# A change to a kernel

A Trainium2 kernel in Tile. Each change is traced through the code before it is run; then its result is given, and at the end why.

## The reference

~~~python
import math
import jax, jax.numpy as jnp
from jax import lax
import numpy as np
D_MODEL = 2048
BATCH = 1
SEQ = 256
DEPTH = 1
N_MEM = 256
BRANCH_W = 1024
N_BRANCH = 3
CHUNK = 128
SG_GROUPS = 8
SG_GROUP_W = BRANCH_W // SG_GROUPS
SSM_GROUP_W = 16
SSM_GROUPS = BRANCH_W // SSM_GROUP_W
SSM_STATE = 64
XA_HEADS = 4
XA_HEAD_DIM = BRANCH_W // XA_HEADS
N_IN = 7 * BRANCH_W + N_BRANCH * D_MODEL
EPS = 1e-6
DT_MIN = 1e-3
DT_MAX = 1e-1
EIG_CLIP = 1e-4
kernel_name = 'hybrid_sg_s5_memxattn_trunk'
def rms_norm(x, g):
    xf = x.astype(jnp.float32)
    y = xf * lax.rsqrt(jnp.mean(xf * xf, axis=-1, keepdims=True) + EPS)
    return (y * g.astype(jnp.float32)).astype(x.dtype)
def layer_norm(x, g, b):
    xf = x.astype(jnp.float32)
    mu = jnp.mean(xf, axis=-1, keepdims=True)
    xc = xf - mu
    y = xc * lax.rsqrt(jnp.mean(xc * xc, axis=-1, keepdims=True) + EPS)
    return (y * g.astype(jnp.float32) + b.astype(jnp.float32)).astype(x.dtype)
def spatial_gating(u, v, ln_g, ln_b, w_s, b_s):
    bsz, seq, _ = v.shape
    n_chunks = seq // CHUNK
    vn = layer_norm(v, ln_g, ln_b).reshape(bsz, n_chunks, CHUNK, SG_GROUPS, SG_GROUP_W)
    causal = jnp.tril(jnp.ones((CHUNK, CHUNK), dtype=bool))
    w = jnp.where(causal[None], w_s, 0).astype(vn.dtype)
    z = jnp.einsum('gts,bcsgd->bctgd', w, vn) + b_s.T[None, None, :, :, None].astype(vn.dtype)
    return u * z.reshape(bsz, seq, BRANCH_W)
def s5_branch(u, a_re, a_im, log_dt, b_re, b_im, c_re, c_im, d, glu_w, glu_b):
    bsz, seq, _ = u.shape
    f32 = jnp.float32
    uf = u.astype(f32).reshape(bsz, seq, SSM_GROUPS, SSM_GROUP_W)
    lam = lax.complex(jnp.minimum(a_re.astype(f32), -EIG_CLIP), a_im.astype(f32))
    dt = jnp.exp(log_dt.astype(f32))[:, None]
    lam_bar = jnp.exp(lam * dt)
    b_mat = lax.complex(b_re.astype(f32), b_im.astype(f32))
    b_bar = ((lam_bar - 1) / lam)[:, :, None] * b_mat
    c_mat = lax.complex(c_re.astype(f32), c_im.astype(f32))
    bu = jnp.einsum('bsgh,gph->bsgp', uf.astype(jnp.complex64), b_bar)
    a_el = jnp.broadcast_to(lam_bar, bu.shape)
    def combine(left, right):
        a_l, s_l = left
        a_r, s_r = right
        return a_r * a_l, a_r * s_l + s_r
    _, states = lax.associative_scan(combine, (a_el, bu), axis=1)
    y = jnp.einsum('bsgp,ghp->bsgh', states, c_mat).real + d.astype(f32) * uf
    y = jax.nn.gelu(y.reshape(bsz, seq, BRANCH_W)).astype(u.dtype)
    return y * jax.nn.sigmoid(y @ glu_w + glu_b)
def memory_cross_attention(q, mem_n, w_k, w_v):
    bsz, seq, _ = q.shape
    n_mem = mem_n.shape[1]
    qh = q.reshape(bsz, seq, XA_HEADS, XA_HEAD_DIM)
    k = (mem_n @ w_k).reshape(bsz, n_mem, XA_HEADS, XA_HEAD_DIM)
    v = (mem_n @ w_v).reshape(bsz, n_mem, XA_HEADS, XA_HEAD_DIM)
    scores = jnp.einsum('bshd,bmhd->bhsm', qh, k).astype(jnp.float32) * (XA_HEAD_DIM ** -0.5)
    p = jax.nn.softmax(scores, axis=-1).astype(v.dtype)
    o = jnp.einsum('bhsm,bmhd->bshd', p, v)
    return o.reshape(bsz, seq, BRANCH_W)
def hybrid_layer(x, mem, pre_g, post_g, mem_g, w_in, sg_ln_g, sg_ln_b, sg_w, sg_b,
                 a_re, a_im, log_dt, b_re, b_im, c_re, c_im, d, glu_w, glu_b,
                 xa_wk, xa_wv, w_branch, w_out):
    bsz, seq, _ = x.shape
    h = rms_norm(x, pre_g)
    proj = h @ w_in
    splits = [BRANCH_W * i for i in range(1, 8)]
    a_u, a_v, a_g, b_x, b_g, x_q, x_g, gate_logits = jnp.split(proj, splits, axis=-1)
    y_a = spatial_gating(a_u, a_v, sg_ln_g, sg_ln_b, sg_w, sg_b) * jax.nn.silu(a_g)
    y_b = s5_branch(b_x, a_re, a_im, log_dt, b_re, b_im, c_re, c_im, d, glu_w, glu_b) * jax.nn.silu(b_g)
    y_x = memory_cross_attention(x_q, rms_norm(mem, mem_g), xa_wk, xa_wv) * jax.nn.silu(x_g)
    ys = jnp.stack([y_a, y_b, y_x], axis=2)
    branch = jnp.einsum('bsnc,ncd->bsnd', ys, w_branch)
    gates = jax.nn.sigmoid(gate_logits.reshape(bsz, seq, N_BRANCH, D_MODEL))
    merged = jnp.sum(gates * branch, axis=2)
    out = merged @ w_out
    return x + rms_norm(out, post_g)
def setup_inputs(seed: int = 0) -> dict:
    key = jax.random.key(seed)
    ks = jax.random.split(key, 26)
    f32 = jnp.float32
    def nrm(k, shape, scale):
        return jax.random.normal(k, shape, f32) * scale
    L, D, W = DEPTH, D_MODEL, BRANCH_W
    G, H, P = SSM_GROUPS, SSM_GROUP_W, SSM_STATE
    x = nrm(ks[0], (BATCH, SEQ, D), 1.0)
    mem = nrm(ks[1], (BATCH, N_MEM, D), 1.0)
    pre_norm_g = 1.0 + nrm(ks[2], (L, D), 0.05)
    post_norm_g = 1.0 + nrm(ks[3], (L, D), 0.05)
    mem_norm_g = 1.0 + nrm(ks[4], (L, D), 0.05)
    w_in = nrm(ks[5], (L, D, N_IN), D ** -0.5)
    sg_ln_g = 1.0 + nrm(ks[6], (L, W), 0.05)
    sg_ln_b = nrm(ks[7], (L, W), 0.01)
    sg_w = nrm(ks[8], (L, SG_GROUPS, CHUNK, CHUNK), 0.5 * CHUNK ** -0.5)
    sg_b = 1.0 + nrm(ks[9], (L, SG_GROUPS, CHUNK), 0.1)
    ssm_a_re = -0.5 + nrm(ks[10], (L, G, P), 0.01)
    ssm_a_im = jnp.broadcast_to(math.pi * jnp.arange(P, dtype=f32), (L, G, P))
    ssm_log_dt = jax.random.uniform(ks[11], (L, G), f32, math.log(DT_MIN), math.log(DT_MAX))
    ssm_b_re = nrm(ks[12], (L, G, P, H), (2 * H) ** -0.5)
    ssm_b_im = nrm(ks[13], (L, G, P, H), (2 * H) ** -0.5)
    ssm_c_re = nrm(ks[14], (L, G, H, P), P ** -0.5)
    ssm_c_im = nrm(ks[15], (L, G, H, P), P ** -0.5)
    ssm_d = nrm(ks[16], (L, G, H), 0.5)
    glu_w = nrm(ks[17], (L, W, W), W ** -0.5)
    glu_b = nrm(ks[18], (L, W), 0.01)
    xa_wk = nrm(ks[19], (L, D, W), D ** -0.5)
    xa_wv = nrm(ks[20], (L, D, W), D ** -0.5)
    w_branch = nrm(ks[21], (L, N_BRANCH, W, D), W ** -0.5)
    w_out = nrm(ks[22], (L, D, D), D ** -0.5)
    return {'x': x, 'mem': mem, 'pre_norm_g': pre_norm_g, 'post_norm_g': post_norm_g,
            'mem_norm_g': mem_norm_g, 'w_in': w_in, 'sg_ln_g': sg_ln_g, 'sg_ln_b': sg_ln_b,
            'sg_w': sg_w, 'sg_b': sg_b, 'ssm_a_re': ssm_a_re, 'ssm_a_im': ssm_a_im,
            'ssm_log_dt': ssm_log_dt, 'ssm_b_re': ssm_b_re, 'ssm_b_im': ssm_b_im,
            'ssm_c_re': ssm_c_re, 'ssm_c_im': ssm_c_im, 'ssm_d': ssm_d, 'glu_w': glu_w,
            'glu_b': glu_b, 'xa_wk': xa_wk, 'xa_wv': xa_wv, 'w_branch': w_branch, 'w_out': w_out}
def reference(x, mem, pre_norm_g, post_norm_g, mem_norm_g, w_in, sg_ln_g, sg_ln_b, sg_w, sg_b,
              ssm_a_re, ssm_a_im, ssm_log_dt, ssm_b_re, ssm_b_im, ssm_c_re, ssm_c_im, ssm_d,
              glu_w, glu_b, xa_wk, xa_wv, w_branch, w_out):
    for l in range(DEPTH):
        x = hybrid_layer(x, mem, pre_norm_g[l], post_norm_g[l], mem_norm_g[l], w_in[l],
                         sg_ln_g[l], sg_ln_b[l], sg_w[l], sg_b[l],
                         ssm_a_re[l], ssm_a_im[l], ssm_log_dt[l], ssm_b_re[l], ssm_b_im[l],
                         ssm_c_re[l], ssm_c_im[l], ssm_d[l], glu_w[l], glu_b[l],
                         xa_wk[l], xa_wv[l], w_branch[l], w_out[l])
    return x
_drawn_inputs = setup_inputs
def setup_inputs(seed=0):
    import zlib
    import numpy as np
    out = dict(_drawn_inputs(seed))
    spreads = {}
    factors = {'mem_norm_g': 8.0,
     'sg_ln_g': 29.974,
     'sg_ln_b': 200.0,
     'ssm_a_re': 64.0,
     'ssm_a_im': 30.184,
     'ssm_log_dt': 30.504,
     'ssm_b_re': 41.464,
     'ssm_b_im': 41.36,
     'ssm_c_re': 41.208,
     'ssm_c_im': 41.704,
     'glu_w': 26.779,
     'glu_b': 200.0,
     'sg_b': 5.263,
     'ssm_d': 3.41}
    for name, (base, spread) in spreads.items():
        noise = np.random.default_rng([zlib.crc32(name.encode()), seed]).standard_normal(out[name].shape)
        drawn = base * np.exp(spread * noise) if base else spread * noise
        out[name] = __import__('jax').numpy.asarray(drawn.astype(out[name].dtype))
    for name, factor in factors.items():
        out[name] = (out[name] * factor).astype(out[name].dtype)
    return out
~~~

## The kernel

This version passes the check below. Parts that the changes do not touch are left out, as marked.

~~~python
import math
from contextlib import ExitStack
import concourse.bass as bass
import concourse.tile as tile
from concourse import mybir
from concourse.masks import make_identity
from concourse._compat import with_exitstack
F32 = mybir.dt.float32
F32R = mybir.dt.float32r
I32 = mybir.dt.int32
AF = mybir.ActivationFunctionType
ALU = mybir.AluOpType
AX = mybir.AxisListType
PSUM = bass.MemoryType.PSUM
P = 128
D = 2048
T = 256
W = 1024
NQ = 32
EPS = 1e-6
EIG_CLIP = 1e-4
LOG2E = 1.4426950408889634
LN2_HI = 0.693359375
LN2_LO = -2.12194440054690583e-4
INV2PI = 1.0 / (2.0 * math.pi)
PI2_1 = 6.28125
PI2_2 = 0.0019340515136718750
PI2_3 = 2.0 * math.pi - PI2_1 - PI2_2
RND = 12582912.0
AHEAD = 250
BEHIND = 0
RT = (0.5,0.8,0.3,0.7,0.1,0.6,1.35)
GELU_S = 2.0 * math.sqrt(2.0 / math.pi)
GELU_C = 0.044715
@with_exitstack
def trunk(ctx: ExitStack, tc: tile.TileContext, I, out):
    nc = tc.nc
    v, a, g, pe = nc.vector, nc.scalar, nc.gpsimd, nc.tensor
    const = ctx.enter_context(tc.tile_pool(name="const", bufs=1))
    big = ctx.enter_context(tc.tile_pool(name="big", bufs=1))
    rawp = ctx.enter_context(tc.tile_pool(name="rawp", bufs=3))
    hip = ctx.enter_context(tc.tile_pool(name="hip", bufs=3))
    wk = ctx.enter_context(tc.tile_pool(name="wk", bufs=2))
    s5p = ctx.enter_context(tc.tile_pool(name="s5p", bufs=2))
    s5c = ctx.enter_context(tc.tile_pool(name="s5c", bufs=1))
    accp = ctx.enter_context(tc.tile_pool(name="accp", bufs=2, space=PSUM))
    bup = ctx.enter_context(tc.tile_pool(name="bup", bufs=2, space=PSUM))
    yp = ctx.enter_context(tc.tile_pool(name="yp", bufs=1, space=PSUM))
    miscp = ctx.enter_context(tc.tile_pool(name="miscp", bufs=1, space=PSUM))
    n_ = [0]
    def nm(s):
        n_[0] += 1
        return f"{s}_{n_[0]}"
    def slot(tag, shape, dt=F32):
        return big.tile(shape, dt, tag=tag, name=nm(tag))
    def small(shape, dt=F32):
        s = nm("sm")
        return const.tile(shape, dt, tag=s, name=s)
    def load(src):
        t = rawp.tile([P, 2048], F32, tag="raw", name=nm("raw"))
        nc.sync.dma_start(out=t, in_=src)
        return t
    def split(src):
        hi = hip.tile([P, 1024], F32R, tag="hi", name=nm("hi"))
        lo = hip.tile([P, 1024], F32R, tag="lo", name=nm("lo"))
        with tc.high_priority(offset=AHEAD):
            split_to(hi, lo, src)
        return hi, lo
    def split_to(hi, lo, src):
        a.copy(out=hi, in_=src)
        v.tensor_tensor(out=lo, in0=src, in1=hi.bitcast(F32), op=ALU.subtract)
    def rsqrt(src, n):
        y = small([P, n])
        t = small([P, n])
        h = small([P, n])
        v.tensor_scalar(out=y.bitcast(I32), in0=src.bitcast(I32), scalar1=1, scalar2=None,
                        op0=ALU.arith_shift_right)
        v.tensor_scalar(out=y.bitcast(I32), in0=y.bitcast(I32), scalar1=-1.0, scalar2=float(0x5F3759DF),
                        op0=ALU.mult, op1=ALU.add)
        v.tensor_scalar(out=h, in0=src, scalar1=-0.5, scalar2=None, op0=ALU.mult)
        for _ in range(3):
            v.tensor_tensor(out=t, in0=y, in1=y, op=ALU.mult)
# ... lines 83 to 85 left out
    def acc_tile():
        return accp.tile([P, 2, 512], F32, tag="acc", name=nm("acc"))
    warm = const.tile([P, 1], F32, name="warm")
    g.memset(warm, 0.0)
    a.activation(out=warm, in_=warm, func=AF.Sigmoid)
    vecs = const.tile([P, 16 + 16 + 8 + 8], F32, name="vecs")
    nc.scalar.dma_start(out=vecs, in_=I["vecs"])
    g_pre, g_mem, d_s5, glu_b = vecs[:, 0:16], vecs[:, 16:32], vecs[:, 32:40], vecs[:, 40:48]
    def norm_split(src, gv, dst, k0):
        for k in range(len(dst)):
            kk = k0 + k
            r = src[:, k * T:(k + 1) * T]
            a.activation(out=dst[k][:, 0], in_=r, func=AF.Copy, scale=gv[:, kk:kk + 1])
            v.scalar_tensor_tensor(out=dst[k][:, 1], in0=r, scalar=gv[:, kk:kk + 1],
                                   in1=dst[k][:, 0].bitcast(F32), op0=ALU.mult, op1=ALU.subtract)
    def cm_mm(ps, wh, wl, hl, first, last):
        if not first:
            pe.matmul(ps[:, 0:T], lhsT=wl, rhs=hl[:, 0], start=False, stop=False)
        pe.matmul(ps, lhsT=wh, rhs=hl.rearrange("p h t -> p (h t)"), start=first, stop=last)
        if first:
            pe.matmul(ps[:, 0:T], lhsT=wl, rhs=hl[:, 0], start=False, stop=False)
    def tm_mm(ps, wh, wl, hl, ts_, first, last):
        pe.matmul(ps, lhsT=hl[:, 0, ts_], rhs=wh, start=first, stop=False)
        pe.matmul(ps, lhsT=hl[:, 0, ts_], rhs=wl, start=False, stop=False)
        pe.matmul(ps, lhsT=hl[:, 1, ts_], rhs=wh, start=False, stop=last)
    bg = [iter(()), 0.0, []]
    def bg_next(_):
        n = 0
        while True:
            c = next(bg[0], None)
            if c is None:
                print("left", n)
                return n
            n += 1
    def pump(credit):
        with tc.high_priority(offset=-BEHIND):
            pump_(credit)
    def pump_(credit):
        bg[1] += credit
        for gen in list(bg[2]):
            while True:
                c = next(gen, "end")
                if c == "end":
                    bg[2].remove(gen)
                    break
                if c is None:
                    break
                bg[1] -= c
        while bg[1] > 0:
            c = next(bg[0], None)
            if c is None:
                bg[1] = 0.0
                return
            bg[1] -= c
    rate = {"cm": 0.62, "tm": RT[6]}
    def cm_block(ps, raw, hl):
        for hf in range(2):
            wh, wl = split(raw[:, hf * 1024:(hf + 1) * 1024])
            for k in range(8):
                kk = hf * 8 + k
                cm_mm(ps, wh[:, k * P:(k + 1) * P], wl[:, k * P:(k + 1) * P], hl[kk], kk == 0, kk == 15)
            pump(rate["cm"])
    def tm_quarter(acc, raw, hl, kq, nk):
        for hf in range(2):
            wh, wl = split(raw[:, hf * 1024:(hf + 1) * 1024])
            for k in range(2):
                kk = kq * 4 + hf * 2 + k
                sl = slice(k * 512, (k + 1) * 512)
                for tb in range(2):
                    tm_mm(acc[tb], wh[:, sl], wl[:, sl], hl[kk], slice(tb * P, (tb + 1) * P), kk == 0, kk == nk - 1)
            pump(rate["tm"])
    def fold(ps, bc):
        t = wk.tile([P, 2, T], F32, tag="w0", name=nm("f"))
        a.copy(out=t, in_=ps[:, :, T:2 * T])
        v.tensor_tensor(out=t, in0=ps[:, :, 0:T], in1=t, op=ALU.add)
        return t
    def cm_pairs(src, nblk, hl, evac):
        for bp in range(nblk // 2):
            ps = acc_tile()
            for b in range(2):
                cm_block(ps[:, b], load(src[2 * bp + b]), hl)
            evac(bp, ps)
    xhl = [const.tile([P, 2, T], F32R, name=f"x{k}") for k in range(16)]
    u = slot("U", [P, 8, T])
    acc0 = [acc_tile(), acc_tile()]
    for pc in range(8):
        raw = rawp.tile([P, 2, 768], F32, tag="raw", name=nm("st"), padded_shape=[P, 2, 1024])
        wh = hip.tile([P, 2, 512], F32R, tag="hi", name=nm("hi"))
        wl = hip.tile([P, 2, 512], F32R, tag="lo", name=nm("lo"))
        parts = [slice(0, 1), slice(1, 2)] if pc == 0 else [slice(0, 2)]
        for q in parts:
            nc.sync.dma_start(out=raw[:, q], in_=I["start"][pc][:, q])
        for q in parts:
            for k in range(q.start, q.stop):
                norm_split(raw[:, k, 0:T], g_pre, xhl[2 * pc + k:2 * pc + k + 1], 2 * pc + k)
            split_to(wh[:, q], wl[:, q], raw[:, q, T:768])
            for k in range(q.start, q.stop):
                for b in range(4):
                    ws = slice(b * P, (b + 1) * P)
                    kk = 2 * pc + k
                    cm_mm(acc0[b // 2][:, b % 2], wh[:, k, ws], wl[:, k, ws], xhl[kk], kk == 0, kk == 15)
    ident = const.tile([P, P], F32, name="ident")
    make_identity(nc, ident)
    sp = const.tile([P, 3, NQ], F32, name="sp")
    Cin = [s5p.tile([P, NQ, 16], F32, tag="E", name=nm("Cin")) for _ in range(2)]
    def rms_sq(src):
        ss = small([P, 2])
        r = load(src)
        for hf in range(2):
            rr = r[:, hf * 1024:(hf + 1) * 1024]
            a.activation(out=rr, in_=rr, func=AF.Square, accum_out=ss[:, hf:hf + 1])
        return ss
    nrm = {}
    def rms_row(key, sss, targets):
        ss = small([P, 2])
        for tb in range(2):
            v.tensor_tensor(out=ss[:, tb:tb + 1], in0=sss[tb][:, 0:1], in1=sss[tb][:, 1:2], op=ALU.add)
        ms = small([P, 2])
        v.tensor_scalar(out=ms, in0=ss, scalar1=1.0 / D, scalar2=EPS, op0=ALU.mult, op1=ALU.add)
        yield 0.3
        yield None
        rstd = rsqrt(ms, 2)
        yield 0.8
        yield None
        ones = wk.tile([P, P], F32, tag="w1", name=nm("ones"), padded_shape=[P, 512])
        g.memset(ones, 1.0)
        dg = wk.tile([P, T], F32, tag="w1", name=nm("dg"), padded_shape=[P, 512])
        for tb in range(2):
# ... lines 214 to 217 left out
        ps = miscp.tile([P, 512], F32, tag="misc", name=nm("bc"))
        for tb in range(2):
            ts_ = slice(tb * P, (tb + 1) * P)
            pe.matmul(ps[:, ts_], lhsT=ones, rhs=dg[:, ts_], start=True, stop=True)
        bc = const.tile([P, 1, T], F32, name=f"bc_{key}")
        yield None
# ... lines 224 to 226 left out
        for t, m in targets:
            for i in range(4):
# ... lines 229 to 231 left out
                yield None
            nrm[m] = True
    def mul_to(dst, t, bc):
        v.tensor_tensor(out=dst, in0=t, in1=bc, op=ALU.mult)
    mh = [slot(f"H{i}", [P, 4, 2, T], F32R) for i in range(4)]
    mhl = [mh[k // 4][:, k % 4] for k in range(16)]
    def mem_half(hf):
        r = load(I["memT"][:, hf])
        with tc.high_priority(offset=AHEAD):
            norm_split(r, g_mem, mhl[hf * 8:hf * 8 + 8], hf * 8)
    def fold_u(d, ps):
        a.copy(out=d, in_=ps[..., T:2 * T])
        v.tensor_tensor(out=d, in0=ps[..., 0:T], in1=d, op=ALU.add)
    b45 = [bup.tile([P, 512], F32, tag="bu", name=f"bx{i}") for i in (4, 5)]
# ... lines 246 to 249 left out
    ps = acc_tile()
# ... lines 251 to 258 left out
    cbt = s5c.tile([P, NQ, 2, 32], F32, tag="cb", name="cb")
    g.memset(cbt, 0.0)
    NB = 16
    base = s5c.tile([P, NQ, 2, NB], F32, name="ebase")
    s5r = const.tile([P, NQ], F32, name="s5r")
    pwr = const.tile([P, 8, 2, NQ], F32, name="pwr")
    def tsc(o, i, s1, s2, o0, o1=ALU.bypass):
        v.tensor_scalar(out=o, in0=i, scalar1=s1, scalar2=s2, op0=o0, op1=o1)
    def tt(o, i0, i1, op):
        v.tensor_tensor(out=o, in0=i0, in1=i1, op=op)
    def stt(o, i0, s, i1, o0, o1):
        v.scalar_tensor_tensor(out=o, in0=i0, scalar=s, in1=i1, op0=o0, op1=o1)
    def s5_tables():
        cnt = [0]
        tS = [s5p.tile([P, 16, NQ], F32, tag="s", name=nm("tS"), bufs=4) for _ in range(3)]
        def st():
            cnt[0] += 1
            return tS[(cnt[0] - 1) // 16][:, (cnt[0] - 1) % 16, :]
# ... lines 277 to 335 left out
        cs = st()
# ... lines 337 to 362 left out
        t4 = [s5p.tile([P, NQ, 16], F32, tag="P1", name=nm("t4")) for _ in range(2)]
        q1 = [s5p.tile([P, NQ, NB], F32, tag="P2", name=nm("q1")) for _ in range(2)]
# ... lines 365 to 382 left out
        for lv in range(8):
            m = 1 << lv
            if m < NB:
                cr = pwr[:, lv, 0].unsqueeze(2).broadcast_to([P, NQ, m])
                ci = pwr[:, lv, 1].unsqueeze(2).broadcast_to([P, NQ, m])
                A, B = q1[0][:, :, 0:m], q1[1][:, :, 0:m]
# ... lines 389 to 404 left out
    def s5_load(q):
        rw = s5p.tile([P, 2, P], F32, tag="rw", name=nm("sb"))
        g.dma_start(out=rw, in_=I["s5b"][q])
        return rw
    def s5_prep(q, rw, hl):
        j = q % 4
        B4 = s5p.tile([P, 2, P], F32R, tag="B4", name=nm("B4"))
        U4 = s5p.tile([P, T], F32R, tag="U4", name=nm("U4"))
        if j == 0:
            hl = s5p.tile([P, 2, T], F32R, tag="uhl", name=nm("uhl"), bufs=1)
# ... lines 415 to 423 left out
    def e_start(q):
        E = s5p.tile([P, 2, T], F32, tag="E", name=nm("E"))
        a.copy(out=E[:, :, 0:NB], in_=base[:, q])
        return E
    def e_level(E, q, lv):
        m = 1 << lv
        cr, ci = pwr[:, lv, 0, q:q + 1], pwr[:, lv, 1, q:q + 1]
        t = wk.tile([P, 2, m], F32, tag="w2", name=nm("t"), padded_shape=[P, 2, P])
        a.activation(out=t, in_=E[:, :, 0:m], func=AF.Copy, scale=ci)
        stt(E[:, 0, m:2 * m], E[:, 0, 0:m], cr, t[:, 1, :], ALU.mult, ALU.subtract)
        stt(E[:, 1, m:2 * m], E[:, 1, 0:m], cr, t[:, 0, :], ALU.mult, ALU.add)
        return 0.13 + 2 * m * 0.00104
    def bu_mm(B4, U4):
        bu = bup.tile([P, 2, T], F32, tag="bu", name=nm("bu"))
        for ri in range(2):
            pe.matmul(bu[:, ri, :], lhsT=B4[:, ri, :], rhs=U4, start=True, stop=True)
        return bu
    def s5_main():
        yield from s5_tables()
        while "u" not in nrm:
            yield None
        B4, U4, hl = yield from s5_prep(0, s5_load(0), None)
        rw = s5_load(1)
        E = e_start(0)
        for lv in range(4, 8):
            yield e_level(E, 0, lv)
        bu = bu_mm(B4, U4)
        B4, U4, hl = yield from s5_prep(1, rw, hl)
        rw = s5_load(2)
        ss = []
        pend = None
        for q in range(NQ):
            nE = e_start(q + 1) if q + 1 < NQ else None
            Er = E[:, 0:1, :].broadcast_to([P, 2, T])
            Ei = E[:, 1:2, :].broadcast_to([P, 2, T])
            p1 = s5p.tile([P, 2, T], F32, tag="P1", name=nm("p1"))
            p2 = s5p.tile([P, 2, T], F32, tag="P2", name=nm("p2"))
            if nE is not None:
                yield e_level(nE, q + 1, 4)
            tt(p1, bu, Er, ALU.mult)
            tt(p2, bu, Ei, ALU.mult)
            yield 1.2
            if nE is not None:
                yield e_level(nE, q + 1, 5)
            tt(p1[:, 0], p1[:, 0], p2[:, 1], ALU.add)
            tt(p1[:, 1], p1[:, 1], p2[:, 0], ALU.subtract)
            yield 0.7
            nbu = bu_mm(B4, U4) if q + 1 < NQ else None
            if q + 2 < NQ:
                B4, U4, hl = yield from s5_prep(q + 2, rw, hl)
# ... lines 474 to 478 left out
            yield 1.2
            if pend is not None:
                yield from s5_gelu(*pend)
                pend = None
            if nE is not None:
                yield e_level(nE, q + 1, 6)
            tt(p1, p2, Er, ALU.mult)
            tt(p2, p2, Ei, ALU.mult)
            yield 1.2
            s = s5p.tile([P, 2, T], F32, tag="s", name=nm("s"), bufs=4)
            tt(s[:, 0], p1[:, 0], p2[:, 1], ALU.subtract)
            tt(s[:, 1], p1[:, 1], p2[:, 0], ALU.add)
            yield 0.7
            if nE is not None:
                yield e_level(nE, q + 1, 7)
            ss.append(s)
            if q % 4 == 3:
                cb = q // 4
                ps = yp.tile([P, T], F32, tag="y", name=nm("y"), padded_shape=[P, 512])
                for ri in range(2):
                    for j in range(4):
                        pe.matmul(ps[32 * j:32 * j + 32, :], lhsT=cbt[:, cb * 4 + j, ri, :], rhs=ss[j][:, ri, :],
                                  start=ri == 0, stop=ri == 1, tile_position=(0, 32 * j))
                pend = (cb, ps)
                ss = []
            E, bu = nE, nbu
        yield from s5_gelu(*pend)
    def s5_gelu(cb, ps):
        y = u[:, cb, :]
        stt(y, y, d_s5[:, cb:cb + 1], ps, ALU.mult, ALU.add)
        t = wk.tile([P, T], F32, tag="w2", name=nm("gl"))
        a.activation(out=t, in_=y, func=AF.Square)
        yield 0.35
        tsc(t, t, GELU_C, 1.0, ALU.mult, ALU.add)
        tt(t, t, y, ALU.mult)
        a.activation(out=t, in_=t, func=AF.Sigmoid, scale=GELU_S)
        yield 0.5
        tt(y, y, t, ALU.mult)
        yield 0.35
    qT = slot("X0", [P, 8, T])
    bg[0] = s5_main()
    ssx, ssm = [], []
    def evac_q(bp, ps):
        fold_u(qT[:, 2 * bp:2 * bp + 2, :], ps)
        if bp < 2:
            mem_half(bp)
        else:
            ssx.append(rms_sq(I["x"][bp - 2]))
        if bp == 3:
            bg[2].append(rms_row("x", ssx, ((u, "u"), (qT, "q"))))
    rate["cm"] = RT[0]
    cm_pairs(I["w_xq"], 8, xhl, evac_q)
    rate["cm"] = RT[1]
    kT = slot("M0", [P, 8, T])
    vv = slot("M1", [P, 2, W])
    def evac_k(bp, ps):
        fold_u(kT[:, 2 * bp:2 * bp + 2, :], ps)
        if bp < 2:
            ssm.append(rms_sq(I["mem"][bp]))
        if bp == 3:
            bg[2].append(rms_row("m", ssm, ((kT, "k"),)))
    def tm_rows(src, hl, dst, key):
        for n in range(2):
            acc = acc_tile()
            for kq in range(4):
                tm_quarter([acc[:, 0], acc[:, 1]], load(src[n, kq]), hl, kq, 16)
            for tb in range(2):
                a.activation(out=dst[:, tb, n * 512:(n + 1) * 512], in_=acc[:, tb], func=AF.Copy,
                             scale=nrm[key][0][:, tb:tb + 1])
    cm_pairs(I["wk"], 8, mhl, evac_k)
    tm_rows(I["wv"], mhl, vv, "m")
    rstd_x, rx2 = nrm["x"]
    sx = slot("H0", [P, 8, T])
    def silu(ps, d):
        mul_to(d, fold(ps, rx2), rx2)
        t = wk.tile([P, 2, T], F32, tag="w0", name=nm("sl"))
        a.activation(out=t, in_=d, func=AF.Sigmoid)
        v.tensor_tensor(out=d, in0=d, in1=t, op=ALU.mult)
    yX = [slot("H2", [P, 4, 2, T], F32R), slot("H3", [P, 4, 2, T], F32R)]
    pT = slot("H1", [P, 4, 2, T])
    def attn_scores(h):
        sc = miscp.tile([P, 2, T], F32, tag="misc", name=nm("sc"))
# ... lines 561 to 568 left out
        p = wk.tile([P, 2, T], F32, tag="w1", name=nm("p"))
# ... lines 570 to 576 left out
    def attn_t(h, p):
        tp = miscp.tile([P, 2, T], F32, tag="misc", name=nm("tp"))
        for mb in range(2):
            for qb in range(2):
                pe.transpose(tp[:, mb, qb * P:(qb + 1) * P], p[:, qb, mb * P:(mb + 1) * P], ident)
        a.copy(out=pT[:, h], in_=tp)
    def attn_out(h):
        po = miscp.tile([P, 2, T], F32, tag="misc", name=nm("po"))
        for c in range(2):
            for mb in range(2):
                pe.matmul(po[:, c, :], lhsT=vv[:, mb, (2 * h + c) * P:(2 * h + c + 1) * P], rhs=pT[:, h, mb, :],
                          start=mb == 0, stop=mb == 1)
        t = wk.tile([P, 2, T], F32, tag="w0", name=nm("o"))
        v.tensor_tensor(out=t, in0=po, in1=sx[:, 2 * h:2 * h + 2, :], op=ALU.mult)
        d = yX[h // 2][:, 2 * (h % 2):2 * (h % 2) + 2]
        split_to(d[:, :, 0], d[:, :, 1], t)
    prob = {}
    def evac_xg(bp, ps):
        silu(ps, sx[:, 2 * bp:2 * bp + 2, :])
        prob[bp] = attn_scores(bp)
        if bp:
            attn_t(bp - 1, prob[bp - 1])
# ... lines 599 to 601 left out
    def hls(tiles):
        return [tiles[k // 4][:, k % 4] for k in range(8)]
    def merge(n, yhl, hook, sink):
        for c in range(4):
            G = acc_tile()
# ... lines 607 to 611 left out
            sg = wk.tile([P, 2, 512], F32, tag="w0", name=nm("g"))
# ... lines 613 to 616 left out
            sink(c, sg, Bp)
    def csl(c):
        return slice(c * 512, (c + 1) * 512)
    def sink_first(c, sg, Bp):
        for tb in range(2):
            v.tensor_tensor(out=mg[tb][:, csl(c)], in0=Bp[:, tb], in1=sg[:, tb], op=ALU.mult)
    def sink_mid(c, sg, Bp):
        v.tensor_tensor(out=sg, in0=Bp, in1=sg, op=ALU.mult)
        for tb in range(2):
            v.tensor_tensor(out=mg[tb][:, csl(c)], in0=mg[tb][:, csl(c)], in1=sg[:, tb], op=ALU.add)
    def h0():
        attn_t(3, prob[3])
    def h1():
        attn_out(0)
        attn_out(1)
    def h2():
        attn_out(2)
        attn_out(3)
    mgk = {}
    class Lazy:
        def __getitem__(self, tb):
            if tb not in mgk:
                mgk[tb] = slot(f"M{tb}", [P, D])
            return mgk[tb]
# ... lines 641 to 653 left out
    def layer_norm():
        for tb in range(2):
# ... lines 656 to 661 left out
            ve = small([P, 1])
            v.tensor_scalar(out=ve, in0=mv[:, 1:2], scalar1=EPS, scalar2=None, op0=ALU.add)
            yield None
            rs = rsqrt(ve, 1)
            yield 1.0
            yield None
            for hf in range(2):
                h = slice(hf * 512, (hf + 1) * 512)
                tsc(vt[:, tb, h], vt[:, tb, h], mv[:, 0:1], rs, ALU.subtract, ALU.mult)
                tt(vt[:, tb, h], vt[:, tb, h], lnr[:, 0, h], ALU.mult)
                yield 0.9
# ... lines 673 to 675 left out
                yield None
    bg[2].append(layer_norm())
    yA = []
    def sg_z(bp):
        gg = 2 * bp
        ps = miscp.tile([P, 2, T], F32, tag="misc", name=nm("z"))
        for i in range(2):
            for tb in range(2):
                pe.matmul(ps[:, i, tb * P:(tb + 1) * P], lhsT=vt[:, tb, (gg + i) * P:(gg + i + 1) * P],
                          rhs=sg_wT[:, gg + i, :], start=True, stop=True)
        yield None
        t = wk.tile([P, 2, 2, P], F32, tag="w1", name=nm("zz"))
        for tb in range(2):
# ... lines 689 to 694 left out
        d = yA[bp // 2][:, 2 * (bp % 2):2 * (bp % 2) + 2]
        split_to(d[:, :, 0], d[:, :, 1], t)
        yield 1.2
    rate["cm"] = RT[3]
    cm_pairs(I["w_ag"], 8, xhl, lambda bp, ps: silu(ps, zT[:, 2 * bp:2 * bp + 2, :]))
    assert not bg[2] or next(bg[2][0], None) is None
    rate["cm"] = RT[4]
    yA += [slot("H3", [P, 4, 2, T], F32R), slot("X0", [P, 4, 2, T], F32R)]
    def evac_au(bp, ps):
        t = fold(ps, rx2)
        mul_to(t, t, rx2)
        d = zT[:, 2 * bp:2 * bp + 2, :]
        v.tensor_tensor(out=d, in0=d, in1=t, op=ALU.mult)
        bg[2].append(sg_z(bp))
    cm_pairs(I["w_au"], 8, xhl, evac_au)
    merge(0, hls(yA), {}, sink_mid)
    sb = slot("X0", [P, 8, T])
    rate["cm"] = RT[5]
    cm_pairs(I["w_bg"], 8, xhl, lambda bp, ps: silu(ps, sb[:, 2 * bp:2 * bp + 2, :]))
    sgB = [slot("H0", [P, D]), slot("H1", [P, D])]
    for c in range(4):
        G = acc_tile()
        for kq in range(4):
            tm_quarter([G[:, 0], G[:, 1]], load(I["w_gate"][1, c, kq]), xhl, kq, 16)
        for tb in range(2):
            a.activation(out=sgB[tb][:, csl(c)], in_=G[:, tb], func=AF.Sigmoid, scale=rstd_x[:, tb:tb + 1])
    rest = sum(bg_next(1e9) for _ in range(1))
    yg = [slot("H2", [P, 4, 2, T], F32R), slot("H3", [P, 4, 2, T], F32R)]
    for k in range(4):
        d = yg[k // 2][:, 2 * (k % 2):2 * (k % 2) + 2]
        split_to(d[:, :, 0], d[:, :, 1], u[:, 2 * k:2 * k + 2, :])
    ygl = hls(yg)
    yB = []
    for tag, n in (("s", 4), ("P1", 2), ("P2", 2)):
        yB += [s5p.tile([P, 2, T], F32R, tag=tag, name=nm("yB"), bufs=n) for _ in range(n)]
    for bp in range(4):
        ps = acc_tile()
        raw = load(I["glu"][bp])
        for b in range(2):
            wh, wl = split(raw[:, b * 1024:(b + 1) * 1024])
            for k in range(8):
                cm_mm(ps[:, b], wh[:, k * P:(k + 1) * P], wl[:, k * P:(k + 1) * P], ygl[k], k == 0, k == 7)
        t = fold(ps, None)
        for i in range(2):
            a.activation(out=t[:, i, :], in_=t[:, i, :], func=AF.Sigmoid, bias=glu_b[:, 2 * bp + i:2 * bp + i + 1])
        b = slice(2 * bp, 2 * bp + 2)
        v.tensor_tensor(out=t, in0=t, in1=u[:, b, :], op=ALU.mult)
        v.tensor_tensor(out=t, in0=t, in1=sb[:, b, :], op=ALU.mult)
        for i in range(2):
            d = yB[2 * bp + i]
            split_to(d[:, 0], d[:, 1], t[:, i])
    mm = {}
    def mm_tile(i):
        if i not in mm:
            mm[i] = slot(("H2", "H3", "U", "X0")[i], [P, 4, 2, T], F32R)
        return mm[i]
    for c in range(4):
        Bp = acc_tile()
        for kq in range(2):
            tm_quarter([Bp[:, 0], Bp[:, 1]], load(I["w_br"][1, c, kq]), yB, kq, 8)
        for tb in range(2):
            d = sgB[tb][:, csl(c)]
            v.tensor_tensor(out=d, in0=Bp[:, tb], in1=d, op=ALU.mult)
            v.tensor_tensor(out=mg[tb][:, csl(c)], in0=mg[tb][:, csl(c)], in1=d, op=ALU.add)
        for hf in range(2):
            tp = miscp.tile([P, 2, T], F32, tag="misc", name=nm("mt"))
            for i in range(2):
                db = c * 4 + hf * 2 + i
                for tb in range(2):
                    pe.transpose(tp[:, i, tb * P:(tb + 1) * P], mg[tb][:, db * P:(db + 1) * P], ident)
            d = mm_tile(c)[:, 2 * hf:2 * hf + 2]
            split_to(d[:, :, 0], d[:, :, 1], tp)
    mhl2 = [mm[k // 4][:, k % 4] for k in range(16)]
    gpost = s5c.tile([P, 1, D], F32, tag="cb", name="gpost")
    nc.scalar.dma_start(out=gpost, in_=I["g_post"].broadcast_to([P, 1, D]))
    xo = [slot("H0", [P, D]), slot("H1", [P, D])]
    for tb in range(2):
        nc.scalar.dma_start(out=xo[tb], in_=I["x"][tb])
    og = [slot("M0", [P, D]), slot("M1", [P, D])]
    ssq = small([P, 2, 4])
    ss = small([P, 2])
    for n in range(4):
        if n < 3:
            acc = acc_tile()
            at = [acc[:, 0], acc[:, 1]]
        else:
            at = [bup.tile([P, 512], F32, tag="bu", name=nm("oacc")) for _ in range(2)]
        for kq in range(4):
            tm_quarter(at, load(I["w_out"][n, kq]), mhl2, kq, 16)
        for tb in range(2):
            t = wk.tile([P, 512], F32, tag="w1", name=nm("sq"))
            a.activation(out=t, in_=at[tb], func=AF.Square, accum_out=ssq[:, tb, n:n + 1])
            v.tensor_tensor(out=og[tb][:, csl(n)], in0=at[tb], in1=gpost[:, 0, csl(n)], op=ALU.mult)
        if n == 2:
            v.tensor_reduce(out=ss, in_=ssq[:, :, 0:3], axis=AX.X, op=ALU.add)
            v.tensor_scalar(out=ss, in0=ss, scalar1=1.0 / D, scalar2=EPS, op0=ALU.mult, op1=ALU.add)
            a.activation(out=warm, in_=ss[:, 0:1], func=AF.Sqrt)
    ro = small([P, 2])
    ms = small([P, 2])
    rt = small([P, 2])
    for tb in range(2):
        c = slice(tb, tb + 1)
        a.activation(out=rt[:, c], in_=ssq[:, tb, 3:4], func=AF.Sqrt, scale=1.0 / D, bias=ss[:, c])
        v.scalar_tensor_tensor(out=ms[:, c], in0=ssq[:, tb, 3:4], scalar=1.0 / D, in1=ss[:, c], op0=ALU.mult,
                               op1=ALU.add)
        v.tensor_scalar(out=ms[:, c], in0=ms[:, c], scalar1=-0.5, scalar2=None, op0=ALU.mult)
        v.reciprocal(out=ro[:, c], in_=rt[:, c])
        stt(rt[:, c], ro[:, c], ms[:, c], ro[:, c], ALU.mult, ALU.mult)
        stt(ro[:, c], rt[:, c], 1.5, ro[:, c], ALU.add, ALU.mult)
    for n in range(4):
        for tb in range(2):
            ns = csl(n)
            v.scalar_tensor_tensor(out=og[tb][:, ns], in0=og[tb][:, ns], scalar=ro[:, tb:tb + 1], in1=xo[tb][:, ns],
                                   op0=ALU.mult, op1=ALU.add)
            nc.sync.dma_start(out=out[tb, :, ns], in_=og[tb][:, ns])
def layouts(inp):
    import numpy as np
    f = {k: np.asarray(x) for k, x in inp.items()}
    o = {}
    def cm(w):
        nb = w.shape[1] // 128
        kb = w.shape[0] // 128
        return np.ascontiguousarray(w.reshape(kb, 128, nb, 128).transpose(2, 1, 0, 3).reshape(nb, 128, kb * 128))
    def cm2(w):
        nb = w.shape[1] // 256
        kb = w.shape[0] // 128
        return np.ascontiguousarray(
            w.reshape(kb, 128, nb, 2, 128).transpose(2, 1, 3, 0, 4).reshape(nb, 128, 2 * kb * 128))
    def tm(w):
        nn = w.shape[1] // 512
        kq = w.shape[0] // 512
        return np.ascontiguousarray(w.reshape(kq, 4, 128, nn, 512).transpose(3, 0, 2, 1, 4).reshape(nn, kq, 128, 2048))
    def colT(m, n):
        return np.ascontiguousarray(
            m.T.reshape(n, 16 // n, 128, 256).transpose(2, 0, 1, 3).reshape(128, n, 4096 // n))
    x, mem = f["x"][0], f["mem"][0]
    o["x"] = x.reshape(2, 128, 2048)
    o["mem"] = mem.reshape(2, 128, 2048)
    o["memT"] = colT(mem, 2)
    def chv(z):
        return z.reshape(-1, 128).T
    o["vecs"] = np.ascontiguousarray(np.concatenate(
        [chv(f["pre_norm_g"][0]), chv(f["mem_norm_g"][0]), chv(f["ssm_d"][0].reshape(-1)), chv(f["glu_b"][0])], axis=1))
    w = f["w_in"][0]
    for i, n in enumerate(("w_au", "w_av", "w_ag", "w_bx", "w_bg", "w_xq", "w_xg")):
        c = w[:, i * 1024:(i + 1) * 1024]
        if n == "w_bx":
            o["start"] = np.ascontiguousarray(np.concatenate(
                [x.T.reshape(8, 2, 128, 256), c[:, :512].reshape(8, 2, 128, 512)], axis=3).transpose(0, 2, 1, 3))
            c = c[:, 512:]
        o[n] = tm(c) if n == "w_av" else cm(c)
    o["w_gate"] = np.stack([tm(w[:, 7168 + n * 2048:7168 + (n + 1) * 2048]) for n in range(3)])
    o["w_br"] = np.stack([tm(f["w_branch"][0, n]) for n in range(3)])
    o["wk"] = cm(f["xa_wk"][0])
    o["wv"] = tm(f["xa_wv"][0])
    o["glu"] = cm2(f["glu_w"][0])
    o["w_out"] = tm(f["w_out"][0])
    o["sg_wT"] = np.ascontiguousarray(f["sg_w"][0].transpose(2, 0, 1))
    o["sg_b"] = f["sg_b"][0].reshape(1, 8, 128)
    o["sg_ln"] = np.stack([f["sg_ln_g"][0], f["sg_ln_b"][0]]).reshape(1, 2, 1024)
    o["g_post"] = f["post_norm_g"][0].reshape(1, 1, 2048)
    def gp(z):
        return z.reshape(32, 128).T
    o["s5p"] = np.ascontiguousarray(np.stack(
        [gp(f["ssm_a_re"][0]), gp(f["ssm_a_im"][0]), gp(np.repeat(f["ssm_log_dt"][0][:, None], 64, axis=1))], axis=1))
    o["s5c"] = np.ascontiguousarray(np.stack(
        [f[n][0].transpose(0, 2, 1).reshape(32, 128, 16).transpose(1, 0, 2) for n in ("ssm_c_re", "ssm_c_im")], axis=1))
    bt = np.zeros((8, 4, 4, 2, 16, 2, 2, 64), np.float32)
    for r, n in enumerate(("ssm_b_re", "ssm_b_im")):
        b = f[n][0].reshape(8, 4, 2, 64, 16)
        for gl in range(2):
            for z in range(4):
                bt[:, :, z, gl, :, r, gl, :] = b[:, :, gl].transpose(0, 1, 3, 2)
    o["s5b"] = np.ascontiguousarray(
        bt.reshape(32, 128, 2, 128))
    return o
def kernel(**inputs):
    import numpy as np
    import concourse.bacc as bacc
    from concourse.bass_utils import run_bass_kernel_spmd
    arrays = {k: np.ascontiguousarray(x) for k, x in layouts(inputs).items()}
    nc = bacc.Bacc("TRN2", target_bir_lowering=False, num_devices=1)
    I = {k: nc.dram_tensor(k, x.shape, mybir.dt.from_np(x.dtype), kind="ExternalInput").ap()
         for k, x in arrays.items()}
    out = nc.dram_tensor("y_out", (2, 128, 2048), F32, kind="ExternalOutput").ap()
    with tile.TileContext(nc) as tc:
        trunk(tc, I, out)
    r = run_bass_kernel_spmd(nc, [arrays], core_ids=[0])
    return np.asarray(r.results[0]["y_out"]).reshape(1, 256, 2048)
~~~

## The check

Each version is built for the chip and then run in the instruction-level simulator with its race detector on. The run must end, and the outputs must be finite and agree with the reference within bounds. A version can fail by a data race, a semaphore race, a deadlock, NaN or inf, wrong values, a read of memory that it has not written, or a refusal by the build. The simulator fills memory that was never written with NaN and refuses most reads of bytes that still belong to an earlier tile. Tile gives a tile its slot at its first write; tiles of one tag take their slots in the order in which the code first writes them, while other ready work may be reordered; a deadlock over slots is found when the kernel is built.

## Change 1, to the kernel above

~~~diff
--- before.py
+++ after.py
@@ -8,6 +8,7 @@
 F32 = mybir.dt.float32
 F32R = mybir.dt.float32r
 I32 = mybir.dt.int32
+BF16 = mybir.dt.bfloat16
 AF = mybir.ActivationFunctionType
 ALU = mybir.AluOpType
 AX = mybir.AxisListType
@@ -29,7 +30,8 @@
 RND = 12582912.0
 AHEAD = 250
 BEHIND = 0
-RT = (0.5,0.8,0.3,0.7,0.1,0.6,1.35)
+NWARM = 8
+RT = (0.6, 0.9, 0.4, 0.7, 0.3, 0.8, 1.4)
 GELU_S = 2.0 * math.sqrt(2.0 / math.pi)
 GELU_C = 0.044715
 @with_exitstack
@@ -109,14 +111,6 @@
         pe.matmul(ps, lhsT=hl[:, 0, ts_], rhs=wl, start=False, stop=False)
         pe.matmul(ps, lhsT=hl[:, 1, ts_], rhs=wh, start=False, stop=last)
     bg = [iter(()), 0.0, []]
-    def bg_next(_):
-        n = 0
-        while True:
-            c = next(bg[0], None)
-            if c is None:
-                print("left", n)
-                return n
-            n += 1
     def pump(credit):
         with tc.high_priority(offset=-BEHIND):
             pump_(credit)
@@ -132,8 +126,8 @@
                     break
                 bg[1] -= c
         while bg[1] > 0:
-            c = next(bg[0], None)
-            if c is None:
+            c = next(bg[0], "end")
+            if c in (None, "end"):
                 bg[1] = 0.0
                 return
             bg[1] -= c
@@ -165,6 +159,11 @@
             for b in range(2):
                 cm_block(ps[:, b], load(src[2 * bp + b]), hl)
             evac(bp, ps)
+    wz = wk.tile([P, 512], BF16, tag="w1", name="wz", padded_shape=[P, 1024])
+    g.memset(wz, 0.0)
+    wps = miscp.tile([P, 512], F32, tag="misc", name="wps")
+    for _ in range(NWARM):
+        pe.matmul(wps, lhsT=wz[:, 0:P], rhs=wz, start=True, stop=True)
     xhl = [const.tile([P, 2, T], F32R, name=f"x{k}") for k in range(16)]
     u = slot("U", [P, 8, T])
     acc0 = [acc_tile(), acc_tile()]
@@ -172,9 +171,13 @@
         raw = rawp.tile([P, 2, 768], F32, tag="raw", name=nm("st"), padded_shape=[P, 2, 1024])
         wh = hip.tile([P, 2, 512], F32R, tag="hi", name=nm("hi"))
         wl = hip.tile([P, 2, 512], F32R, tag="lo", name=nm("lo"))
-        parts = [slice(0, 1), slice(1, 2)] if pc == 0 else [slice(0, 2)]
+        parts = [slice(0, 1), slice(1, 2)] if pc < 3 else [slice(0, 2)]
         for q in parts:
-            nc.sync.dma_start(out=raw[:, q], in_=I["start"][pc][:, q])
+            if pc == 0 and q.start == 0:
+                nc.sync.dma_start(out=raw[:, q, 0:T], in_=I["start"][pc][:, q, 0:T])
+                nc.sync.dma_start(out=raw[:, q, T:768], in_=I["start"][pc][:, q, T:768])
+            else:
+                nc.sync.dma_start(out=raw[:, q], in_=I["start"][pc][:, q])
         for q in parts:
             for k in range(q.start, q.stop):
                 norm_split(raw[:, k, 0:T], g_pre, xhl[2 * pc + k:2 * pc + k + 1], 2 * pc + k)
@@ -493,6 +496,8 @@
                 yield e_level(nE, q + 1, 7)
             ss.append(s)
             if q % 4 == 3:
+                yield None
+                yield None
                 cb = q // 4
                 ps = yp.tile([P, T], F32, tag="y", name=nm("y"), padded_shape=[P, 512])
                 for ri in range(2):
@@ -718,7 +723,7 @@
             tm_quarter([G[:, 0], G[:, 1]], load(I["w_gate"][1, c, kq]), xhl, kq, 16)
         for tb in range(2):
             a.activation(out=sgB[tb][:, csl(c)], in_=G[:, tb], func=AF.Sigmoid, scale=rstd_x[:, tb:tb + 1])
-    rest = sum(bg_next(1e9) for _ in range(1))
+    print("left", sum(1 for _ in bg[0]))
     yg = [slot("H2", [P, 4, 2, T], F32R), slot("H3", [P, 4, 2, T], F32R)]
     for k in range(4):
         d = yg[k // 2][:, 2 * (k % 2):2 * (k % 2) + 2]
@@ -771,41 +776,66 @@
     for tb in range(2):
         nc.scalar.dma_start(out=xo[tb], in_=I["x"][tb])
     og = [slot("M0", [P, D]), slot("M1", [P, D])]
-    ssq = small([P, 2, 4])
+    ssq = small([P, 2, 5])
     ss = small([P, 2])
-    for n in range(4):
-        if n < 3:
-            acc = acc_tile()
-            at = [acc[:, 0], acc[:, 1]]
-        else:
-            at = [bup.tile([P, 512], F32, tag="bu", name=nm("oacc")) for _ in range(2)]
+    def evac_out(tb, ps, n, cs):
+        t = wk.tile([P, cs.stop - cs.start], F32, tag="w1", name=nm("sq"), padded_shape=[P, 512])
+        a.activation(out=t, in_=ps, func=AF.Square, accum_out=ssq[:, tb, n:n + 1])
+        v.tensor_tensor(out=og[tb][:, cs], in0=ps, in1=gpost[:, 0, cs], op=ALU.mult)
+    for n in range(3):
+        acc = acc_tile()
         for kq in range(4):
-            tm_quarter(at, load(I["w_out"][n, kq]), mhl2, kq, 16)
+            tm_quarter([acc[:, 0], acc[:, 1]], load(I["w_out"][n, kq]), mhl2, kq, 16)
         for tb in range(2):
-            t = wk.tile([P, 512], F32, tag="w1", name=nm("sq"))
-            a.activation(out=t, in_=at[tb], func=AF.Square, accum_out=ssq[:, tb, n:n + 1])
-            v.tensor_tensor(out=og[tb][:, csl(n)], in0=at[tb], in1=gpost[:, 0, csl(n)], op=ALU.mult)
-        if n == 2:
-            v.tensor_reduce(out=ss, in_=ssq[:, :, 0:3], axis=AX.X, op=ALU.add)
-            v.tensor_scalar(out=ss, in0=ss, scalar1=1.0 / D, scalar2=EPS, op0=ALU.mult, op1=ALU.add)
-            a.activation(out=warm, in_=ss[:, 0:1], func=AF.Sqrt)
+            evac_out(tb, acc[:, tb], n, csl(n))
+    def tm_k(ps, wh, wl, k, tb):
+        tm_mm(ps, wh, wl, mhl2[k], slice(tb * P, (tb + 1) * P), k == 0, k == 15)
+    acc = acc_tile()
+    for kh in range(2):
+        raw = load(I["w_out3"][0, kh])
+        for hf in range(2):
+            wh, wl = split(raw[:, hf * 1024:(hf + 1) * 1024])
+            for k in range(4):
+                for tb in range(2):
+                    tm_k(acc[:, tb, 0:T], wh[:, k * T:(k + 1) * T], wl[:, k * T:(k + 1) * T], kh * 8 + hf * 4 + k, tb)
+    for tb in range(2):
+        evac_out(tb, acc[:, tb, 0:T], 3, slice(1536, 1792))
+    v.tensor_reduce(out=ss, in_=ssq[:, :, 0:4], axis=AX.X, op=ALU.add)
+    v.tensor_scalar(out=ss, in0=ss, scalar1=1.0 / D, scalar2=EPS, op0=ALU.mult, op1=ALU.add)
+    a.activation(out=warm, in_=ss[:, 0:1], func=AF.Sqrt)
+    wks = []
+    for kh in range(2):
+        raw = load(I["w_out3"][1, kh])
+        for hf in range(2):
+            src = raw[:, hf * 1024:(hf + 1) * 1024]
+            if kh == 0 and hf == 0:
+                for i in range(2):
+                    wh = s5p.tile([P, 512], F32R, tag="s", name=nm("wh"), bufs=4)
+                    wl = s5p.tile([P, 512], F32R, tag="s", name=nm("wl"), bufs=4)
+                    split_to(wh, wl, src[:, i * 512:(i + 1) * 512])
+                    wks += [(wh[:, k * T:(k + 1) * T], wl[:, k * T:(k + 1) * T]) for k in range(2)]
+            else:
+                wh, wl = split(src)
+                wks += [(wh[:, k * T:(k + 1) * T], wl[:, k * T:(k + 1) * T]) for k in range(4)]
+    at = [bup.tile([P, 512], F32, tag="bu", name=nm("oacc")) for _ in range(2)]
     ro = small([P, 2])
     ms = small([P, 2])
     rt = small([P, 2])
     for tb in range(2):
+        ps = at[tb][:, 0:T]
+        for k in range(16):
+            tm_k(ps, wks[k][0], wks[k][1], k, tb)
         c = slice(tb, tb + 1)
-        a.activation(out=rt[:, c], in_=ssq[:, tb, 3:4], func=AF.Sqrt, scale=1.0 / D, bias=ss[:, c])
-        v.scalar_tensor_tensor(out=ms[:, c], in0=ssq[:, tb, 3:4], scalar=1.0 / D, in1=ss[:, c], op0=ALU.mult,
-                               op1=ALU.add)
-        v.tensor_scalar(out=ms[:, c], in0=ms[:, c], scalar1=-0.5, scalar2=None, op0=ALU.mult)
+        evac_out(tb, ps, 4, slice(1792, 2048))
+        a.activation(out=rt[:, c], in_=ssq[:, tb, 4:5], func=AF.Sqrt, scale=1.0 / D, bias=ss[:, c])
+        stt(ms[:, c], ssq[:, tb, 4:5], 1.0 / D, ss[:, c], ALU.mult, ALU.add)
+        tsc(ms[:, c], ms[:, c], -0.5, None, ALU.mult)
         v.reciprocal(out=ro[:, c], in_=rt[:, c])
         stt(rt[:, c], ro[:, c], ms[:, c], ro[:, c], ALU.mult, ALU.mult)
         stt(ro[:, c], rt[:, c], 1.5, ro[:, c], ALU.add, ALU.mult)
-    for n in range(4):
-        for tb in range(2):
+        for n in range(4):
             ns = csl(n)
-            v.scalar_tensor_tensor(out=og[tb][:, ns], in0=og[tb][:, ns], scalar=ro[:, tb:tb + 1], in1=xo[tb][:, ns],
-                                   op0=ALU.mult, op1=ALU.add)
+            stt(og[tb][:, ns], og[tb][:, ns], ro[:, c], xo[tb][:, ns], ALU.mult, ALU.add)
             nc.sync.dma_start(out=out[tb, :, ns], in_=og[tb][:, ns])
 def layouts(inp):
     import numpy as np
@@ -848,7 +878,10 @@
     o["wk"] = cm(f["xa_wk"][0])
     o["wv"] = tm(f["xa_wv"][0])
     o["glu"] = cm2(f["glu_w"][0])
-    o["w_out"] = tm(f["w_out"][0])
+    wo = f["w_out"][0]
+    o["w_out"] = tm(wo[:, :1536])
+    o["w_out3"] = np.ascontiguousarray(
+        wo[:, 1536:].reshape(2, 8, 128, 2, 256).transpose(3, 0, 2, 1, 4).reshape(2, 2, 128, 2048))
     o["sg_wT"] = np.ascontiguousarray(f["sg_w"][0].transpose(2, 0, 1))
     o["sg_b"] = f["sg_b"][0].reshape(1, 8, 128)
     o["sg_ln"] = np.stack([f["sg_ln_g"][0], f["sg_ln_b"][0]]).reshape(1, 2, 1024)
~~~

### Trace

**Step 1: the hunks in order.**
- `BF16`, `NWARM = 8` and a new `RT`: constants. `RT` changes only the credit given to `pump`.
- `bg_next` goes. `pump_` now stops on `None` or `"end"`.
- `wz` (pool `wk`, tag "w1", bf16 [128,512] padded to 1024) and `wps` (tag "misc", one bank), with 8 matmuls.
- Start loop: `pc` 0, 1 and 2 are processed in two parts, and the first piece takes two DMAs.
- `s5_main`: two `yield None` before each `yp` tile.
- The drain becomes `sum(1 for _ in bg[0])`.
- Tail: `ssq` gets 5 columns, `evac_out` is new, three 512-column chunks are followed by two 256-column ones, four F32R tiles go in tag "s", and output is done per `tb`.
- `layouts`: `w_out` covers 1536 columns, and `w_out3` is [2,2,128,2048].

**Step 2: warm-up operands.** Is `wz` written before it is read, and does it fit? `g.memset(wz, 0.0)` fills all 512 columns. `lhsT=wz[:, 0:P]` is [128,128] and `rhs=wz` is [128,512]. The padded size is 1024 × 2 = 2048 bytes, the same as the 512 fp32 elements of the other "w1" tiles. GpSimd writes SBUF only. The output is fp32, 512 columns, which is exactly the one bank that the Trainium skill's PSUM page allows a matmul. The 8 matmuls each have `start=True, stop=True` and run on one engine. Nobody reads `wps`, so its slot is free after the eighth matmul, and the later "misc" tile `ps` in `rms_row` is ordered behind it. `wz` likewise holds one of two "w1" slots only until then.

**Step 3: start loop.** `start` has shape (8,128,2,768). At pc=0 and q=0:1, the DMAs write `raw[:, q, 0:T]` and `raw[:, q, T:768]`, together 768 columns; q=1:2 is one DMA. For pc=1 the two parts cover rows 0 and 1, and for pc=7 a single part covers both. `norm_split` reads 0:T and `split_to` reads T:768 of the same `q`, both written by the DMAs above them. The matmuls for `k` use `wh[:, k, ws]` of the part just split. `kk = 2*pc + k` still runs from 0 to 15, so the `kk == 0` and `kk == 15` flags are unchanged.

The four accumulation groups sit in four different banks, `acc0[b // 2][:, b % 2]`. No group clears another's bits.

**Step 4: the background generator.** Does a `None` in the middle lose work? In `pump_`, `c in (None, "end")` zeroes the credit and returns; the next pump resumes after the yield. An exhausted generator gives "end", so later pumps return too. The old drain stopped at the first `None`, and would now have stopped inside `s5_main`; the new `sum(1 for _ in bg[0])` ignores the value and runs to exhaustion. Could it spin in `while "u" not in nrm`? `rstd_x, rx2 = nrm["x"]` was read earlier, and `rms_row` for x handles `u` as its first target; its remaining steps run one `None` per pump through `bg[2]`, many pumps before the drain. The pump count is unaltered, so the `bg[2]` progress behind the `layer_norm` assert is the same.

**Step 5: tiles held over the new yields.** At q=3, `ss` holds four "s" tiles out of `bufs=4`. Between the yields the foreground code takes no s5p tile. The matmuls then read all four before q=4 writes another. `pend` is consumed in q=4, and the next `yp` tile is made at q=7, so bufs=1 holds. At q=31 the final `s5_gelu(*pend)` consumes the last one. Some lines of `s5_main` and `s5_prep` are left out and are not judged.

**Step 6: weight layout.** `wo[:, 1536:]` reshapes to (kh, k8, p, nh, 256) and transposes to (nh, kh, p, k8, 256). In column half 0, hf covers 1024 columns = four k of 256, and the index `kh * 8 + hf * 4 + k` runs 0..3, 4..7, 8..11, 12..15. For half 1, `wks` gets k=0,1 from i=0, 2,3 from i=1, then 4..7, 8..11 and 12..15: 16 pairs in order. `tm(wo[:, :1536])` gives nn=3 and kq=4, matching `range(3)` and `range(4)`.

**Step 7: slots of the tail.** Suspicion: the held `wks` tiles outnumber their slots. Tag "s" gets wh, wl, wh, wl = 4 tiles of 2048 bytes, `bufs=4`. Those slots were last `yB[0..3]`, released after the `w_br[1]` matmuls, which `mhl2` itself needs. The remaining three `split` calls take 3 "hi" and 3 "lo" slots out of 3, and no later code asks for a seventh. They wait only for matmuls of the preceding half, none of which waits for `wks`. The half-1 raws are 2 tiles out of 3. "bu" has two slots for the two `at` tiles, and the s5 users have ended. No cycle is visible.

**Step 8: accumulation.** In half 0, tb=0 and tb=1 interleave but lie in `acc[:, 0, 0:T]` and `acc[:, 1, 0:T]`, separate banks. In half 1 each `tb` has its own bank. `first_mm` clears a whole bank on the written quadrants, per the Trainium skill's PSUM page, so the separation matters and holds. Each has first k=0 and last k=15.

**Step 9: evacuation and statistics.** `evac_out` has ScalarE and VectorE read one bank. The Trainium skill's PSUM page says that even two reads collide; its Tile-side tracking orders two engines on one bank. `og` columns: 0..1535 by n=0,1,2, then `slice(1536, 1792)` and `slice(1792, 2048)`, so all 2048 are written. `ssq` columns 0..3 are filled for both `tb` before `v.tensor_reduce(... ssq[:, :, 0:4])`; column 4 is written in the loop before the Sqrt. `ss` then includes EPS once, and rt = sqrt(ssq4/D + ss) matches the mean plus EPS. The Newton step is unchanged. `ns` covers only the `og[tb]` of the `tb` already evacuated.

**Step 10: space.** PSUM stays 4+2+1+1 = 8 banks. SBUF grows only by `ssq`, from 32 to 40 bytes plus padding; the total cannot be formed, since slots are left out.

**Step 11: weighing.** No fault was met. The riskiest access is the long hold of `wks`, closed by three `split` calls against `hip` with `bufs=3` and four tiles against `bufs=4`. The doubt left is a builder view of slots under `high_priority`, or the small SBUF growth. The forecast is that the version passes.

Verdict before the run: it passes the check (chance of passing: 88 in 100).

### Result

The version passed the check.

## Why change 1 passed

A near version gave wrong values:

~~~text
output 0 (1, 256, 2048): relative error 2.976e-02 (under 2e-2 is asked for); farthest at (0, 66, 677): -2.210371255874634 for -1.7558941841125488
~~~

From that version to this one:

~~~diff
--- before.py
+++ after.py
@@ -32,5 +32,5 @@
 BEHIND = 0
 NWARM = 8
-RT = (0.5,0.8,0.3,0.7,0.1,0.6,1.35)
+RT = (0.6, 0.9, 0.4, 0.7, 0.3, 0.8, 1.4)
 GELU_S = 2.0 * math.sqrt(2.0 / math.pi)
 GELU_C = 0.044715
@@ -112,12 +112,4 @@
         pe.matmul(ps, lhsT=hl[:, 1, ts_], rhs=wh, start=False, stop=last)
     bg = [iter(()), 0.0, []]
-    def bg_next(_):
-        n = 0
-        while True:
-            c = next(bg[0], None)
-            if c is None:
-                print("left", n)
-                return n
-            n += 1
     def pump(credit):
         with tc.high_priority(offset=-BEHIND):
@@ -135,6 +127,6 @@
                 bg[1] -= c
         while bg[1] > 0:
-            c = next(bg[0], None)
-            if c is None:
+            c = next(bg[0], "end")
+            if c in (None, "end"):
                 bg[1] = 0.0
                 return
@@ -180,7 +172,7 @@
         wh = hip.tile([P, 2, 512], F32R, tag="hi", name=nm("hi"))
         wl = hip.tile([P, 2, 512], F32R, tag="lo", name=nm("lo"))
-        parts = [slice(0, 1), slice(1, 2)] if pc == 0 else [slice(0, 2)]
+        parts = [slice(0, 1), slice(1, 2)] if pc < 3 else [slice(0, 2)]
         for q in parts:
-            if pc == 0:
+            if pc == 0 and q.start == 0:
                 nc.sync.dma_start(out=raw[:, q, 0:T], in_=I["start"][pc][:, q, 0:T])
                 nc.sync.dma_start(out=raw[:, q, T:768], in_=I["start"][pc][:, q, T:768])
@@ -732,5 +724,5 @@
         for tb in range(2):
             a.activation(out=sgB[tb][:, csl(c)], in_=G[:, tb], func=AF.Sigmoid, scale=rstd_x[:, tb:tb + 1])
-    rest = sum(bg_next(1e9) for _ in range(1))
+    print("left", sum(1 for _ in bg[0]))
     yg = [slot("H2", [P, 4, 2, T], F32R), slot("H3", [P, 4, 2, T], F32R)]
     for k in range(4):
~~~

The place most likely to break was the pair of `yield None` lines before each `yp` tile: they put `None` values in the middle of `s5_main`. A drain that stops at the first `None` leaves the scan unfinished. Here `print("left", sum(1 for _ in bg[0]))` ignores the value and runs the generator to exhaustion, so every `y` matmul and `s5_gelu` is emitted before `split_to(..., u[:, 2 * k:2 * k + 2, :])` reads `u`.

The near version keeps `bg_next`, whose loop returns at `if c is None:`, and calls it once through `range(1)`. If work is left when the drain starts, it ends at the next `None`, before the next group of four `q` gets its `yp` tile. The rest of `s5_main` can then be emitted only by the pumps of later `tm_quarter` calls, after `u` has been read. At that read the later blocks of `u` still hold the projected, scaled input without scan output or GELU, which is written memory: finite numbers, no NaN. That fits relative error 2.976e-02 against 2e-2, with an ordinary value off at (0, 66, 677). The rule comes from the code. How many blocks were lost is not printed; the new `RT` also changes how much is left. The start-loop hunk only regroups the transfers and the splits that follow them.

On a chip. No chip run of this version is shown, and a pass in the simulator leaves that open.

The trace in hindsight. The forecast was right. Step 4 decided it: it saw that the old drain "would now have stopped inside `s5_main`" and that the new `sum` ignores the value; the near version's wrong values bear this out. Step 7 counts both tags together and holds: "3 "hi" and 3 "lo" slots out of 3, and no later code asks for a seventh"; a seventh tile would be a fourth of one tag, and exactly three of each are taken. Step 4's "The pump count is unaltered" is true only up to the drain: the last 512 columns of `w_out` no longer go through `tm_quarter`, which drops eight pumps, but all of them come after the `layer_norm` assert. Step 5 and step 10 rested partly on left-out lines. The pass settles the doubts about slots under `high_priority` and SBUF growth for this build.

To carry over. When a change adds `yield None` to a generator, check every loop that consumes it for a stop on `None`, above all the final drain, which must run to exhaustion before its results are read.
